# A change to a kernel

A Trainium2 kernel in raw Bass. Each change is traced through the code before it is run; then its result is given, and at the end why.

## The inputs

From the reference program:

~~~python
D_MODEL = 1024
BATCH = 1
SEQ = 512
DEPTH = 2
N_META = 16
GRID_W = 64
Q_BLOCK = 128
HEAD_DIM = 64
A_HEADS = D_MODEL // 256
A_VDIM = 2 * HEAD_DIM
B_HEADS = D_MODEL // 128
B_KV_HEADS = 2
C_HEADS = D_MODEL // 64
C_KV_HEADS = 2
WINDOW = 128
D_FF = 4 * D_MODEL
REL_BUCKETS = 32
REL_MAX_DIST = 128
REL_HEADS = A_HEADS + C_HEADS
ROPE_THETA = 10000.0
ROPE_AXIS_DIM = HEAD_DIM // 2
EPS = 1e-6
NEG_INF = -1e30
N_EVEN = (DEPTH + 1) // 2
N_ODD = DEPTH // 2
A_Q = A_HEADS * 2 * HEAD_DIM
A_K = A_HEADS * 2 * HEAD_DIM
A_V = A_HEADS * A_VDIM
B_Q = B_HEADS * HEAD_DIM
B_K = B_KV_HEADS * HEAD_DIM
B_V = B_KV_HEADS * HEAD_DIM
EVEN_SPLITS = (A_Q, A_Q + A_K, A_Q + A_K + A_V, A_Q + A_K + A_V + B_Q, A_Q + A_K + A_V + B_Q + B_K)
EVEN_IN = A_Q + A_K + A_V + B_Q + B_K + B_V
EVEN_MIX = A_HEADS * A_VDIM + B_HEADS * HEAD_DIM
C_Q = C_HEADS * HEAD_DIM
C_K = C_KV_HEADS * HEAD_DIM
ODD_SPLITS = (C_Q, C_Q + C_K)
ODD_IN = C_Q + 2 * C_K
ODD_MIX = C_HEADS * HEAD_DIM
def setup_inputs(seed=0):
    out = dict(first_inputs(seed))
    for name, value in second_inputs(seed + 1).items():
        if name != "x":
            out[name + "_2"] = value
    return out
def setup_inputs(seed=0):
    import zlib
    import numpy as np
    out = dict(_drawn_inputs(seed))
    spreads = {}
    factors = {'qk_norm': 8.0,
     'sinks': 8.0,
     'g_mix_2': 3.339,
     'a_re_2': 200.0,
     'a_im_2': 77.696,
     'log_dt_2': 95.704,
     'b_re_2': 148.32,
     'b_im_2': 155.528,
     'c_re_2': 154.752,
     'c_im_2': 137.104,
     'g_ffn_2': 3.1}
    for name, (base, spread) in spreads.items():
        noise = np.random.default_rng([zlib.crc32(name.encode()), seed]).standard_normal(out[name].shape)
        drawn = base * np.exp(spread * noise) if base else spread * noise
        out[name] = __import__('jax').numpy.asarray(drawn.astype(out[name].dtype))
    for name, factor in factors.items():
        out[name] = (out[name] * factor).astype(out[name].dtype)
    return out
~~~

## The kernel

This version passes the check below. Parts that the changes do not touch are left out, as marked.

~~~python
from contextlib import ExitStack, contextmanager
import math
import numpy as np
import concourse.bass as bass
from concourse import mybir
F32 = mybir.dt.float32
F32R = mybir.dt.float32r
I32 = mybir.dt.int32
ALU = mybir.AluOpType
ACT = mybir.ActivationFunctionType
AX_X = mybir.AxisListType.X
ds = bass.ds
P = 128
D_MODEL = 1024
SEQ = 512
N_META = 16
LEN = SEQ + N_META
HALF = LEN // 2
LEAD = 512 - HALF
DT = D_MODEL // P
# ... lines 21 to 29 left out
BIAS_W = 928
# ... lines 31 to 33 left out
BAND_W = LEAD_2 + 3 * P
FIRST_W = LEAD_2 + 2 * P
# ... lines 36 to 42 left out
SUPER = 8
GROUPS_HEADS = [(g, hd) for g in range(3) for hd in range(4)]
# ... lines 45 to 50 left out
def shape_constants():
# ... lines 52 to 63 left out
    rows = np.concatenate([np.repeat(np.arange(8), 64), np.zeros(N_META)]).astype(np.float32)
    cols = np.concatenate([np.tile(np.arange(64), 8), np.zeros(N_META)]).astype(np.float32)
# ... lines 66 to 80 left out
    def __init__(self, eng, sems, split=False):
        self.split = split
        self.eng, self.sems, self.n, self.i, self.per = eng, sems, {}, None, {}
    def at(self, name, back=0):
        v = self.n.get(name, 0) - back
        assert v > 0, name
        if self.i is None or not self.per.get(name, 0):
            return v
        v = self.i * self.per[name] + v
        if self.split:
            v = self.eng.to_reg(v)
            self.eng.wait_ge(self.sems[name], 1)
        return v
    def due(self, name, back=0):
        return self.n.get(name, 0) > back
    def up(self, name, by=1):
        self.saw(name, by)
        return by
    def saw(self, name, by=1):
        self.n[name] = self.n.get(name, 0) + by
    @contextmanager
    def loop(self, turns, per):
        before = dict(self.n)
# ... lines 104 to 117 left out
    out = {"full0": tiles // 2, "full1": tiles // 2, "stored0": tiles // 2, "stored1": tiles // 2,
           "hi": n, "lo": n, "unit_used": n - tiles}
# ... lines 120 to 123 left out
    def __init__(self, name, step, steps, body, peel=0, tail=0, order=None, **more):
        self.order = order
        self.name, self.step, self.steps, self.body, self.peel = name, step, steps, body, peel
# ... lines 127 to 132 left out
        self.tiles, self.units = len(step) * body, units.pop()
# ... lines 134 to 136 left out
        at = self.peel * self.body
# ... lines 138 to 152 left out
def transposed_blocks_program(nc, a, out):
# ... lines 154 to 189 left out
    for n, (g, hd) in enumerate(GROUPS_HEADS):
# ... lines 191 to 222 left out
    with ctx:
        def sb(stack, name, shape, dt=F32):
            return stack.enter_context(nc.sbuf_tensor(name, shape, dt))[tuple(slice(None) for _ in shape)]
# ... lines 226 to 229 left out
        ident = sb(ctx, "ident", [P, P])
# ... lines 231 to 243 left out
        eps, lam_neg, subln, eps_sq = (small[:, n:n + 1] for n in range(4))
# ... lines 245 to 250 left out
        with ExitStack() as s:
            probs_1 = sb(s, "probs_1", [P, RING, 2, LEN])
            probsT_1 = sb(s, "probsT_1", [P, 2, 2, 4, P])
            square_a = sb(s, "square_a", [P, 2, P])
        sb(ctx, "hn_space", [P, 2 * DT * LEN])
        with ExitStack() as s:
            qkv_e = sb(s, "qkv_e", [P, 18, LEN])
            mix_e_hi = sb(s, "mix_e_hi", [P, DT, LEN], F32R)
            mix_e_lo = sb(s, "mix_e_lo", [P, DT, LEN], F32R)
            vtok_e = sb(s, "vtok_e", [P, 5, 5 * P])
            bias_a = sb(s, "bias_a", [P, 4, BIAS_W])
            kx_e = sb(s, "kx_e", [P, 2, LEN])
            zeros = sb(s, "zeros", [P, LEN])
# ... lines 264 to 269 stand in the diff
            rot_e = sb(s, "rot_e", [P, 5, LEN])
            root_e = sb(s, "root_e", [P, 2, LEN])
        with ExitStack() as s:
            sb(s, "pad_x", [P, 34 * LEN])
            xin = sb(s, "xin", [P, 4, D_MODEL])
            meta_in = sb(s, "meta_in", [N_META, D_MODEL])
            rows = sb(s, "rows", [P, P])
# ... lines 277 to 309 left out
        with ExitStack() as s:
            qkv_o = sb(s, "qkv_o", [P, 10, LEN])
            sb(s, "align_o", [P, 96])
            mix_o_hi = sb(s, "mix_o_hi", [P, DT, SEQ], F32R)
            mix_o_lo = sb(s, "mix_o_lo", [P, DT, SEQ], F32R)
# ... lines 315 to 318 left out
            keys_o = sb(s, "keys_o", [P, 2, 2 * BAND_W + 2 * FIRST_W])
# ... lines 320 to 372 left out
        acc = [ctx.enter_context(nc.psum_tensor(f"acc{b}", [P, 2, 512], F32))[:, :, :] for b in range(2)]
        both = ctx.enter_context(nc.psum_tensor("tps", [P, 2, 512], F32))[:, :, :]
        tps = [both[:, b, :] for b in range(2)]
        ops_ = [ctx.enter_context(nc.psum_tensor(f"ops{b}", [P, 512], F32))[:, :] for b in range(2)]
        bias_d = nc.dram_tensor("bias_d", [20, N_REL], F32).ap()
        band_d = nc.dram_tensor("band_d", [20, 512], F32).ap()
        bias_a_d = nc.dram_tensor("bias_a_d", [4, P, BIAS_W], F32).ap()
# ... lines 380 to 385 left out
        sems = {n: ctx.enter_context(nc.semaphore(n)) for n in (
# ... lines 387 to 395 left out
            "hidden_full", "hidden_hi", "hidden_lo",
            "gate", "gated", "mixed_hi", "mixed_lo",
            "negmax", "exp", "recip", "eps_rows", "scaled", "probs", "p_full", "p_stored", "metas",
# ... lines 399 to 405 stand in the diff
            "result", "result_last", "rstd_tok", "out_act", "out_dve", "done")}
        block = ctx.enter_context(nc.Block())
        rstd_tok = stat[:, 0, 0:4]
# ... lines 409 to 412 left out
        flat = [t.rearrange("p f n -> p (f n)") for t in acc]
        flat_t = both.rearrange("p f n -> p (f n)")
        acc1 = [t[:, LEAD:LEAD + LEN] for t in flat]
# ... lines 416 to 430 left out
        def q_cols(t):
            return (P * t, P) if t < 4 else (SEQ, N_META)
        class Pair:
            joint = False
            def turned_metas(self, bank):
                first, n = (1 if self.differ else 0), (1 if self.differ or self.joint else 2)
                at = (1 + first) * self.nq
                rows = 2 * N_META if self.joint else N_META
                return rows, slice(first, first + n), bank[0:rows, at:at + n * self.nq].rearrange(
# ... lines 440 to 449 stand in the diff
                return self.sums[:, o:o + 1] if self.differ else st[:, 2 + o:3 + o]
        def halves(k, own, other, c, n):
            return [(own if o == k else other)[64 * o:64 * o + 64, c:c + n] for o in range(2)]
        def dense_pair(t, q, keys, meta):
            p = Pair()
# ... lines 455 to 499 stand in the diff
            WINDOWS.append((at, lo * P, (hi - lo) * P))
            at += LEAD_2 + (hi - lo) * P
        for i in range(8):
            for t in range(4):
                p = Pair()
                c0, p.nq = q_cols(t)
                lo, hi = max(t - 1, 0), min(t + 2, 4)
# ... lines 507 to 519 stand in the diff
            g = GROUPS_HEADS[n][0]
            return [g == 0 and b > 0 for b in range(4)]
        def wide(b, prev):
            return 2 * P if prev else P
        def bc(t, n):
            return bass.AP(t.tensor, t.offset, [list(x) for x in t.ap] + [[0, n]])
        def start(eng):
            T = Tally(eng, sems, split=eng is nc.scalar or eng is nc.sync)
            T.ring = {"": 0, "t_": 0, "o_": 0}
            T.unit, T.has_tiles = 0, eng is not nc.sync and eng is not nc.gpsimd
# ... lines 530 to 534 left out
        def result(T, kind=""):
# ... lines 536 to 538 left out
        def others(T, kind=""):
# ... lines 540 to 544 left out
        def _(sp):
            T = start(sp)
            def load(dst, src, name):
                sp.dma_start(dst, src).then_inc(sems[name], T.up(name, 16))
# ... lines 549 to 553 left out
            def units(pj, hooks={}, between={}):
                def emit(m0, n):
                    for at in range(n):
                        at = m0 + at
                        m = pj.order[at] if pj.order else at
                        for t, tl in enumerate(pj.step):
                            for w, c0, k0, kt, _, *more in tl:
# ... lines 561 to 563 left out
                                cols = slice(m * P + c0, m * P + c0 + P) if isinstance(m, int) else ds(m * P + c0, P)
# ... lines 565 to 574 left out
            def setup_loads():
# ... lines 576 to 584 left out
                for j in range(CHUNK):
                    with nc.allow_non_contiguous_dma(reason="512 numbers, once"):
                        load(d_chunk[16 * j:16 * j + 16, :], a["d_skip_2"][0].rearrange("g c -> c g"), "lam")
            def swap_heads():
                T.saw("swap_ready", 5)
                sp.wait_ge(sems["swap_ready"], T.at("swap_ready"))
                for q in range(4):
                    r = 32 * q
                    load(rot_e[r:r + 16], qkv_e[r + 16:r + 32, 12:17, :], "rot_in")
                    load(rot_e[r + 16:r + 32], qkv_e[r:r + 16, 12:17, :], "rot_in")
            def bias_a_load():
# ... lines 596 to 601 stand in the diff
                     bass.AP(band_d.tensor, band_d.offset + (4 + hs) * 512 + (P - 1, 2 * P - 1)[n % 2],
                             [[512, 4], [-1, P], [1, w]]), "bands_out")
            def ssm_loads():
                T.saw("vecs")
                sp.wait_ge(sems["vecs"], T.at("vecs"))
                load(rows2[0:16, :], a["a_re_2"][0].rearrange("(j g) p -> j (g p)", g=2), "ssm_par")
                load(rows2[32:48, :], a["a_im_2"][0].rearrange("(j g) p -> j (g p)", g=2), "ssm_par")
                load(ldt[64:80, :], a["log_dt_2"].rearrange("a (j g) -> (a j) g", g=2), "ssm_par")
                for ri, n in enumerate(("re", "im")):
                    load(b_in[:, ri], a[f"b_{n}_2"][0].rearrange("(j g) p c -> (g p) j c", g=2), "ssm_par")
# ... lines 612 to 619 left out
            def bias_c_load(n):
                if n == 0:
                    T.saw("rstd", 3)
                    sp.wait_ge(sems["rstd"], T.at("rstd"))
                    sp.wait_ge(sems["lead_out"], T.at("lead_out"))
                    sp.wait_ge(sems["bands_out"], T.at("bands_out"))
# ... lines 626 to 630 left out
            def rest_of_x():
                load_x(1)
                sp.wait_ge(sems["x_rest"], T.at("x_rest"))
# ... lines 634 to 654 left out
            def ends_load(ri):
                for k in (0, 1):
                    if ri == 0:
                        T.saw(f"ends_out{k}", 4 * 16)
                        sp.wait_ge(sems[f"ends_out{k}"], T.at(f"ends_out{k}"))
# ... lines 660 to 662 left out
            def load_p():
                T.saw("rstd")
                sp.wait_ge(sems["rstd"], T.at("rstd"))
# ... lines 666 to 670 left out
            for q in (1, 3):
                T.saw("out_dve")
                sp.wait_ge(sems["out_dve"], T.at("out_dve"))
                load(out[q * P:(q + 1) * P, :], out_sb[:, q, :], "done")
        @block.gpsimd
        def _(pool):
# ... lines 677 to 682 left out
            def lows(first, end):
                n = first
# ... lines 685 to 687 left out
                turns = (end - n) // 4
                with T.loop(turns, {"hi": 4, "lo": 4}):
                    for s in range(4):
                        low(s, s % 2)
                for n in range(n + 4 * turns, end):
# ... lines 693 to 699 stand in the diff
                        nc.gpsimd.tensor_scalar(a.dest, a.dest, a.squares, None, ALU.mult).then_inc(
                            sems["scaled"], T.up("scaled"))
                    T.saw("recip")
                    pool.wait_ge(sems["recip"], T.at("recip"))
                    st = stat[0:p.nq, s % RING]
                    S = probs_1[0:p.nq, s % RING, 0, 0:p.width]
                    nc.gpsimd.tensor_scalar(S, S, st[:, 4:5], None, ALU.mult).then_inc(
                        sems["scaled"], T.up("scaled"))
            before_even_out = even_in.count + even_last.count + 1
            before_odd_out = sum(x.count for x in order[:order.index(odd_out)]) + 1
            lows(0, before_even_out)
            normalise(B_PAIRS)
            lows(before_even_out, before_odd_out)
            normalise(C_PAIRS)
            lows(before_odd_out, N_UNITS)
        @block.tensor
        def _(pe):
            T = start(pe)
            mm = nc.tensor.matmul
            def open_(kind=""):
                b = take(T, kind)
                if T.due(f"{kind}stored{b}"):
                    pe.wait_ge(sems[f"{kind}stored{b}"], T.at(f"{kind}stored{b}"))
# ... lines 723 to 754 left out
            def unit_ahead(src, parts, wait_for):
                x_hi, x_lo, width = src
# ... lines 757 to 770 left out
            def unit(b, kt, k0, src, first, last, ready=None, again=False, ahead=None, begun=None):
                x_hi, x_lo, width = src
# ... lines 773 to 799 left out
            def project(pj, source=None, ready=None, after_first=None, after={}, after_tile=None, ahead=None, begun=None):
# ... lines 801 to 803 left out
                def emit(m0, n):
                    for m in range(n):
                        for t, tl in enumerate(pj.step):
# ... lines 807 to 812 left out
                            for u, (w, c0, k0, kt, src, *_) in enumerate(tl):
                                last = u == len(tl) - 1
# ... lines 815 to 848 left out
            def attend(pairs, metaT, fill, drain):
# ... lines 850 to 852 left out
                def scores(s):
                    p = pairs[s]
                    if s and pairs[s - 1].differ and not p.differ:
                        T.saw("kswap_in", 5 * 16)
                        pe.wait_ge(sems["kswap_in"], T.at("kswap_in"))
                        T.saw("vmeta_in", 32)
                        pe.wait_ge(sems["vmeta_in"], T.at("vmeta_in"))
                    free = 2 * s if p.wide else 2 * s - 2
                    if s == 0:
                        for kind in ("stored0", "stored1"):
# ... lines 863 to 874 stand in the diff
                        for kind in ("t_stored0", "t_stored1"):
                            pe.wait_ge(sems[kind], T.at(kind))
                    pe.wait_ge(sems["probs"], probs_0 + s + 1)
                    if not p.differ:
                        pe.wait_ge(sems["scaled"], scaled_0 + p.scaled)
# ... lines 880 to 882 left out
                    unit = ident[0:p.nq, 0:p.nq]
                    _, which, to = p.turned_metas(ops_[p.b])
                    if p.joint:
                        both_heads = probs_1[0:p.nq, s % RING].rearrange("p o n -> p (o n)")
                        nc.tensor.transpose(to[:, 0, :], both_heads[:, SEQ:SEQ + 2 * N_META], unit)
                    for o in (1,) if p.differ else (0, 1):
                        S = probs_1[0:p.nq, s % RING, o, :]
                        if not p.joint:
# ... lines 891 to 911 stand in the diff
                        turn(s - LAG)
                    if 0 <= s - LAG - 1 < n:
                        values(s - LAG - 1)
# ... lines 915 to 1004 left out
            def head_sums(n):
                def sums():
# ... lines 1007 to 1041 left out
            pe.wait_ge(sems["kswap_in"], T.at("kswap_in"))
# ... lines 1043 to 1048 left out
            def chunk_ends():
# ... lines 1050 to 1053 left out
                for ri, kind in ((0, "t_"), (1, "o_")):
                    for f in range(2):
                        b = open_(kind)
                        bank = (tps, ops_)[ri][b]
# ... lines 1058 to 1098 left out
                pe.wait_ge(sems["roped"], T.at("roped"))
# ... lines 1100 to 1223 left out
        def _(act):
# ... lines 1225 to 1245 left out
            def project(pj, duty=None, own=(), first=None):
                at_first = [first]
                last = []
# ... lines 1249 to 1275 left out
            def stored(b):
# ... lines 1277 to 1280 left out
            def squares(m, n, second, fresh=None):
# ... lines 1282 to 1329 left out
            def attend(pairs, metaT):
                n, last_square, ring_0 = len(pairs), None, T.ring["o_"]
                stored_0, full_0 = (T.n.get(k, 0) for k in ("s_stored", "p_full"))
                def squares_of(s):
                    a, b = pairs[s], (ring_0 + s) % 2
                    act.wait_ge(sems[f"o_stored{b}"], T.at(f"o_stored{b}", 1))
                    fn(square_a[0:a.nq, s % 2, :], a.dest, ACT.Square, accum_out=a.squares).then_inc(
                        sems["head_sums"], T.up("head_sums"))
                def exponentials(s, o):
                    p = pairs[s]
                    st = stat[0:p.nq, s % RING]
                    S = probs_1[0:p.nq, s % RING, o, 0:p.width]
                    act.wait_ge(sems["s_stored"], stored_0 + 2 * s + o + 1)
                    fn(S, S, ACT.Exp, bias=st[:, o:o + 1], scale=-1.0, accum_out=p.den(st, o)).then_inc(
                        sems["exp"], T.up("exp"))
                def copies(s):
                    p = pairs[s]
                    act.wait_ge(sems["p_full"], full_0 + s + 1)
                    first, k = 1 if p.differ else 0, len(p.tiles[0])
# ... lines 1349 to 1356 stand in the diff
                        src, dst = (x.rearrange("p o k q -> p o (k q)") for x in (src, dst))
                    elif p.differ:
                        src, dst = (x.rearrange("p o k q -> p (o k) q") for x in (src, dst))
                    fn(dst, src, ACT.Copy).then_inc(sems["p_stored"], T.up("p_stored"))
                for s in range(n + LAG):
# ... lines 1362 to 1371 left out
                    if last_square and s == last_square + 2:
                        T.saw("eps_rows")
                        act.wait_ge(sems["eps_rows"], T.at("eps_rows"))
                        fn(dens[:, 3], dens[:, 3], ACT.Sqrt, bias=zeros[:, 0:1], scale=1.0 / 128).then_inc(
# ... lines 1376 to 1378 left out
            def tokens_first(vtok, places):
                for c in places:
                    b = result(T, "t_")
                    act.wait_ge(sems[f"t_full{b}"], T.at(f"t_full{b}"))
                    fn(vtok[:, 0:4, c:c + P], tps[b].rearrange("p (s q) -> p s q", q=P), ACT.Copy).then_inc(
# ... lines 1384 to 1386 left out
                    fn(vtok[0:N_META, 4, c:c + P], tps[b][0:N_META, 0:P], ACT.Copy).then_inc(
# ... lines 1388 to 1407 left out
            fn(small[:, 6:7], eps, ACT.Sqrt).then_inc(sems["metas"], T.up("metas"))
# ... lines 1409 to 1438 left out
            def token_stats():
                for out in (rstd[:, 0:SEQ], rstd[:, SEQ:LEN]):
                    b = result(T, "o_")
                    act.wait_ge(sems[f"o_full{b}"], T.at(f"o_full{b}"))
                    fn(out, ops_[b][:, 0:out.shape[1]], ACT.Copy).then_inc(sems[f"o_stored{b}"], T.up(f"o_stored{b}"))
                T.saw("rstd")
            def even_duty(m, s, t, b):
                if m <= 4:
                    stored(b)
                    fn(sq[:, m % 2, :], qkv_e[:, 12 + m, :], ACT.Square).then_inc(
                        sems["head_square"], T.up("head_square"))
                if 1 <= m <= 5:
                    x = m - 1
                    if x >= 2:
                        T.saw("swap_ready")
                        act.wait_ge(sems["swap_ready"], T.at("swap_ready"))
                    for c, w in ((0, HALF), (HALF, HALF)):
                        o = result(T, "o_")
                        act.wait_ge(sems[f"o_full{o}"], T.at(f"o_full{o}"))
                        fn(root_e[:, x % 2, c:c + w], ops_[o][:, 0:w], ACT.Sqrt, bias=eps,
                           scale=1.0 / 64).then_inc(sems[f"o_stored{o}"], T.up(f"o_stored{o}"))
# ... lines 1460 to 1467 left out
                if m == 2:
                    act.wait_ge(sems["bias_out"], T.at("bias_out"))
                    dma(bias_a_d, bass.AP(bias_d.tensor, bias_d.offset + P - 1, [[N_REL, 4], [-1, P], [1, BIAS_W]]),
# ... lines 1471 to 1477 stand in the diff
                    value_rows()
                if m == 8:
# ... lines 1480 to 1482 left out
                if m == 15:
                    act.wait_ge(sems["bias_out"], T.at("bias_out"))
                    T.saw("roped")
                    act.wait_ge(sems["roped"], T.at("roped"))
# ... lines 1487 to 1501 left out
            def mlp(i, *more):
                for half in range(2):
                    def hidden(m, s, t, b):
# ... lines 1505 to 1508 left out
                        fn(tile((mid_hi, mr_hi)[i], m), x, ACT.Copy).then_inc(
# ... lines 1510 to 1557 left out
                    act.wait_ge(sems["sink_key"], T.at("sink_key"))
                for at, k0, n in WINDOWS[2 * m:2 * m + 2]:
                    fn(keys_o[:, 0, at:at + LEAD_2], k_o[:, SEQ:SEQ + LEAD_2], ACT.Copy).then_inc(
                        sems["keys_packed"], T.up("keys_packed"))
                    fn(keys_o[:, 0, at + LEAD_2:at + LEAD_2 + n], k_o[:, k0:k0 + n], ACT.Copy).then_inc(
                        sems["keys_packed"], T.up("keys_packed"))
            def query_duty(m, s, t, b):
                if m == 0:
                    act.wait_ge(sems["keys_packed"], T.at("keys_packed"))
                    swap_keys(keys_o[:, 1, :], keys_o[:, 0, :])
                    T.saw("cleared", 2)
                    act.wait_ge(sems["cleared"], T.at("cleared"))
                    tokens_first(vtok_o, (0,))
                if m == 6:
                    fn(small[:, 6:7], small[:, 6:7], ACT.Exp, scale=0.0).then_inc(sems["metas"], T.up("metas"))
# ... lines 1573 to 1603 left out
                    act.wait_ge(sems["roped"], T.at("roped"))
# ... lines 1605 to 1611 left out
            def group_exponentials(n):
                g, hd = GROUPS_HEADS[n]
                for b, prev in enumerate(group_keys(n)):
# ... lines 1615 to 1617 left out
                    S = probs_2[:, b, 0:wide(b, prev)]
# ... lines 1619 to 1656 left out
                act.wait_ge(sems["weights"], T.at("weights"))
# ... lines 1658 to 1661 left out
                act.wait_ge(sems["weights"], T.at("weights"))
# ... lines 1663 to 1788 left out
                        fn(small[:, 6:7], eps, ACT.Sqrt).then_inc(sems["metas"], T.up("metas"))
# ... lines 1790 to 1808 left out
        def _(dve):
            T = start(dve)
            v = nc.vector
            def step(ins):
                ins.then_inc(sems["dve"], T.up("dve"))
                dve.wait_ge(sems["dve"], T.at("dve"))
# ... lines 1815 to 1867 left out
                    dve.wait_ge(sems["bias_in"], T.at("bias_in"))
# ... lines 1869 to 1871 left out
            def odd_keys(m, s, t, b):
                dve.wait_ge(sems[f"full{b}"], T.at(f"full{b}"))
                to = qkv_o[:, DT + 1, :] if m else k_o[:, 0:LEN]
# ... lines 1875 to 1896 left out
            def attend(pairs, last_unit):
                n = len(pairs)
                turned_0, full_0 = T.n.get("p_full", 0), [T.n.get(f"s_full{o}", 0) for o in range(2)]
                def tops(s):
# ... lines 1901 to 1903 left out
                    for o in range(2):
                        dve.wait_ge(sems[f"s_full{o}"], full_0[o] + s + 1)
                        bank = flat[o][:, LEAD:] if p.wide else acc[s % 2][:, o, :]
                        v.tensor_tensor_reduce(probs_1[0:p.nq, s % RING, o, 0:p.width], bank[0:p.nq, 0:p.width],
                                               p.bias[o], 1.0, 3e38, ALU.add, ALU.min,
                                               stat[0:p.nq, s % RING, o:o + 1]).then_inc(
                            sems["s_stored"], T.up("s_stored"))
                def shares(s):
# ... lines 1912 to 1915 left out
                    if not p.differ:
                        v.reciprocal(st[:, 4:6], st[:, 2:4]).then_inc(sems["recip"], T.up("recip"))
                        dve.wait_ge(sems["recip"], T.at("recip"))
                        S = probs_1[0:p.nq, s % RING, 1, 0:p.width]
                        v.tensor_scalar(S, S, st[:, 5:6], None, ALU.mult).then_inc(sems["probs"], T.up("probs"))
                        return
                    S = [probs_1[0:p.nq, s % RING, o, 0:p.width] for o in range(2)]
                    step(v.reciprocal(st[:, 5:6], p.den(st, 1)))
                    step(v.scalar_tensor_tensor(st[:, 6:7], st[:, 5:6], lam_neg[0:p.nq], p.den(st, 0), ALU.mult, ALU.mult))
                    v.scalar_tensor_tensor(S[1], S[1], st[:, 6:7], S[0], ALU.mult, ALU.add).then_inc(
                        sems["probs"], T.up("probs"))
                def outputs(s):
# ... lines 1928 to 1941 stand in the diff
                last_output = None
                for s in range(n + LAG + 1):
                    if 0 <= s - LAG - 1 < n:
                        outputs(s - LAG - 1)
                        if pairs[s - LAG - 1].differ and not pairs[s - LAG].differ:
# ... lines 1947 to 1953 left out
                    if last_output and s == last_output + 2:
# ... lines 1955 to 1957 left out
                        v.tensor_tensor(dens[:, 3], dens[:, 3], dens[:, 2], ALU.add).then_inc(
                            sems["eps_rows"], T.up("eps_rows"))
                    if last_output and s == last_output + 4:
                        T.saw("head_norms")
                        dve.wait_ge(sems["head_norms"], T.at("head_norms"))
                        v.reciprocal(dens[:, 3], dens[:, 3]).then_inc(sems["head_norms"], T.up("head_norms"))
# ... lines 1964 to 2213 left out
            for _ in range(2):
                b = others(T, "o_")
                dve.wait_ge(sems[f"o_stored{b}"], T.at(f"o_stored{b}"))
# ... lines 2217 to 2220 left out
            def even_tile(m, s, t, b):
# ... lines 2222 to 2225 left out
                elif x < 8:
                    dve.wait_ge(sems[f"full{b}"], T.at(f"full{b}"))
                    v.tensor_tensor(qkv_e[:, x, 0:N_META], acc1[b][:, SEQ:LEN], rstd[:, SEQ:LEN], ALU.mult).then_inc(
                        sems["dve"], T.up("dve"))
                    store(v.tensor_tensor(qkv_e[:, x, N_META:LEN], real(acc1[b]), real(rstd), ALU.mult), b)
                else:
                    by_rstd(qkv_e)(x, s, t, b)
                if m == 0:
                    gain_products()
                    bias_rows((0, 512))
# ... lines 2236 to 2242 stand in the diff
                    for _ in range(2):
                        o = others(T, "o_")
                        dve.wait_ge(sems[f"o_stored{o}"], T.at(f"o_stored{o}"))
                    step(v.reciprocal(root_e[:, x % 2, :], root_e[:, x % 2, :]))
                    g = gains[:, 64:65] if x < 4 else gains[:, 65:66]
                    q = qkv_e[:, 12 + x, :]
                    v.scalar_tensor_tensor(q, q, g, root_e[:, x % 2, :], ALU.mult, ALU.mult).then_inc(
                        sems["swap_ready"], T.up("swap_ready"))
                if m == 7:
                    lambdas()
                if 9 <= m <= 13:
                    if m == 9:
                        T.saw("rope_in", 16)
                        dve.wait_ge(sems["rope_in"], T.at("rope_in"))
                        T.saw("rot_in", 8 * 16)
                        dve.wait_ge(sems["rot_in"], T.at("rot_in"))
# ... lines 2259 to 2262 left out
                    if m == 13:
                        ins.then_inc(sems["roped"], T.up("roped"))
# ... lines 2265 to 2270 left out
                    step(v.tensor_scalar(lam_neg, lam_neg, -LAM_INIT, None, ALU.add))
                if m == 14:
                    T.saw("bias_out", 32)
# ... lines 2274 to 2281 stand in the diff
            def last_keys():
                T.saw("hi")
                T.saw("lo")
# ... lines 2285 to 2287 left out
                k = qkv_e[:, 7, :]
                c = HALF - N_META
                v.tensor_tensor(k[:, 0:N_META], flat_t[:, 512 + c:512 + HALF], rstd[:, SEQ:LEN], ALU.mult).then_inc(
# ... lines 2291 to 2335 left out
            v.memset(k_o[:, LEN:LEN + 16], 0.0).then_inc(sems["sink_key"], T.up("sink_key"))
            for t in (vtok_o[:, 4, :], metaT_o[:]):
                v.memset(t, 0.0).then_inc(sems["cleared"], T.up("cleared"))
# ... lines 2339 to 2371 left out
            def scan():
                S = state[:, :, :, 1:].rearrange("p r j (c i) -> p r j c i", i=SUPER)
# ... lines 2374 to 2386 left out
                first = [repeat(a_pow[:, ri, :, 0], [2], 1, [SUPER]) for ri in range(2)]
# ... lines 2388 to 2395 left out
                carry = [bc(S[:, ri, :, 0:n, n], n) for ri in range(2)]
# ... lines 2397 to 2444 left out
                dve.wait_ge(sems["rot_in"], T.at("rot_in"))
                dve.wait_ge(sems["stored0"], T.at("stored0"))
                dve.wait_ge(sems["stored1"], T.at("stored1"))
                x = qkv_2[0:32, n % 2, 0:2, :]
                v.tensor_tensor(x, x, rot_s[:], ALU.subtract).then_inc(sems["roped"], T.up("roped"))
            def group_tops(n):
                g, hd = GROUPS_HEADS[n]
# ... lines 2452 to 2470 left out
            def group_outputs(n):
                g, hd = GROUPS_HEADS[n]
# ... lines 2473 to 2533 left out
                    sems["weights"], T.up("weights"))
# ... lines 2535 to 2544 left out
                    sems["weights"], T.up("weights"))
# ... lines 2546 to 2550 left out
            def combine(part):
                for n in (2 * part, 2 * part + 1):
                    hd, g = n // 3, n % 3
# ... lines 2554 to 2751 left out
~~~

## The check

Each version is built for the chip and then run in the instruction-level simulator with its race detector on. The run must end, and the outputs must be finite and agree with the reference within bounds. A version can fail by a data race, a semaphore race, a deadlock, NaN or inf, wrong values, a read of memory that it has not written, or a refusal by the build. The simulator fills memory that was never written with NaN and refuses most reads of bytes that still belong to an earlier tile. The race detector takes semaphore waits and drains, with what follows from them, as order. Queue order serves between TensorE's matmuls and transposes, except in the row-tile case below; on another engine it does not order a compute instruction's write after an earlier compute instruction's read, whatever the distance. It also counts as data races, when nothing orders them, two engines on one PSUM bank and 32-partition quadrant, reads included; two matmuls from different row tiles of one tiling mode into one bank and quadrant; and two Pool instructions in which different Q7 cores both read or both write the same 16 partitions, the cores being counted from each operand's start partition. A wait on an engine's compute instruction covers its earlier compute instructions. Most reads of SBUF or PSUM bytes last written under another tensor's name are refused, padding included.

## Change 1, to the kernel above

~~~diff
--- before.py
+++ after.py
@@ -264,6 +264,8 @@
             dens = sb(s, "dens", [P, 4, 5, 4])
             vm_e = sb(s, "vm_e", [P, 2, P])
             metaT_e = sb(s, "metaT_e", [P, 2, 2, P])
+            q_meta = sb(s, "q_meta", [P, 5 * P])
+            bias_m = sb(s, "bias_m", [P, LEN])
         with ExitStack() as s:
             sb(s, "pad_e", [P, 18 * LEN])
             rope = sb(s, "rope", [P, 2, LEN])
@@ -399,7 +401,7 @@
             "dve", "act",
             "ident_in", "head_norms", "head_sums", "consts", "ends_out0", "ends_out1", "x_in", "x_rest", "meta_in", "vec_in", "vecs", "ssm_par", "ssm_tab", "ssm_out", "ssm_kern",
             "bias_rows", "bias_out", "bias_a_out", "bands_out", "lead_out", "bias_in", "lam", "lam_sum", "tok_root", "diag",
-            "sink_key", "cleared", "rope_in", "swap_ready", "rot_in", "roped", "kswap_in", "keys_packed", "vmeta_in",
+            "sink_key", "cleared", "rope_in", "swap_ready", "rot_in", "roped", "kswap_in", "keys_packed", "vmeta_in", "q_metas",
             "mixer_ready", "h_scaled", "pos_in", "tab_in", "u_ready", "u_out", "u_in", "state_in", "scanned",
             "y_gated", "y_ready", "y_split", "square2", "sumsq2", "attended", "weights", "share_hi", "share_lo", "sel_round", "p_in", "p_split",
             "s_full0", "s_full1", "s_stored", "combined", "group_exp",
@@ -440,10 +442,9 @@
                     "p (o q) -> p o q", o=n)
             def carried(self, bank):
                 at = 4 * P - len(self.carry) * P
-                for tiles in self.carry:
-                    for a, hd, c in tiles:
-                        yield a, bank[:, at:at + a.nq], hd, slice(c, c + a.nq)
-                        at += a.nq
+                for a in self.carry:
+                    yield a, bank[:, at:at + P]
+                    at += P
             differ = False
             carry = ()
             def den(self, st, o):
@@ -455,45 +456,81 @@
             c0, p.nq = q_cols(t)
             p.wide, p.width = True, LEN
             p.q = [q[64 * o:64 * o + 64, c0:c0 + p.nq] for o in range(2)]
-            p.keys = [(c, HALF, keys(c, HALF)) for c in (0, HALF)]
+            p.products = [(o, slice(0, p.nq), c, HALF, p.q[o], keys(c, HALF)[o], True, True)
+                          for c in (0, HALF) for o in range(2)]
             p.meta = meta
             p.tiles = [[x + P * k for k in range(4)] for x in ((0, N_META) if meta else (N_META, N_META))]
             return p
         out_a = qkv_e[:, 8:12, :].rearrange("p a b -> p (a b)")[:, 0:16 * P].rearrange("p (n d) -> p n d", d=P)
         A_PAIRS = []
         for hd in range(4):
-            for t in range(5):
+            for t in range(4):
                 p = dense_pair(t, qkv_e[:, hd, :], lambda c, n, hd=hd: [
                     qkv_e[64 * o:64 * o + 64, 4 + hd, c:c + n] for o in range(2)], 0)
-                c0 = 384 - P * t if t < 4 else 400
+                c0 = 384 - P * t
                 p.differ = True
-                p.sums, p.squares = dens[0:p.nq, 0:2, t, hd], dens[0:p.nq, 3, t, hd:hd + 1]
-                p.bias = [bias_a[0:p.nq, hd, c0:c0 + LEN]] * 2
-                p.v = [[vtok_e[:, k, hd * P:(hd + 1) * P] for k in range(4)] + [vtok_e[:, 4, hd * P:(hd + 1) * P]]]
-                p.dest = out_a[:, 4 * hd + t, :] if t < 4 else qkv_e[0:N_META, 17, hd * P:(hd + 1) * P]
+                p.sums, p.squares = dens[:, 0:2, t, hd], dens[:, 3, t, hd:hd + 1]
+                p.bias = [bias_a[:, hd, c0:c0 + LEN]] * 2
+                p.v = [[vtok_e[:, k, hd * P:(hd + 1) * P] for k in range(5)]]
+                p.dest = out_a[:, 4 * hd + t, :]
+                p.blocks = [(slice(0, P), slice(0, P))]
+                p.mixed = [x[:, hd, P * t:P * t + P] for x in (mix_e_hi, mix_e_lo)]
+                p.part = lambda x: x
                 A_PAIRS.append(p)
+        A_METAS = Pair()
+        A_METAS.wide, A_METAS.width, A_METAS.nq, A_METAS.differ, A_METAS.meta = True, LEN, P, True, 0
+        A_METAS.products = [(o, slice(0, P), c, HALF, q_meta[64 * o:64 * o + 64, hd * P:hd * P + P],
+                             qkv_e[64 * o:64 * o + 64, 4 + hd, c:c + HALF], hd == 0, hd == 3)
+                            for c in (0, HALF) for hd in range(4) for o in range(2)]
+        A_METAS.tiles = [[N_META + P * k for k in range(4)]] * 2
+        A_METAS.sums, A_METAS.squares = dens[:, 0:2, 4, 0], dens[:, 3, 4, 0:1]
+        A_METAS.bias = [bias_m[:]] * 2
+        A_METAS.v = [[vtok_e[:, k, 0:4 * P] for k in range(5)]]
+        A_METAS.dest = qkv_e[:, 17, 0:P]
+        A_METAS.blocks = [(slice(32 * hd, 32 * hd + 32), slice(hd * P, hd * P + P)) for hd in range(4)]
+        A_METAS.mixed = [x[:, 0:4, SEQ:LEN] for x in (mix_e_hi, mix_e_lo)]
+        A_METAS.part = lambda x: x.rearrange("p (h m) -> p h m", m=32)[:, :, 0:N_META]
         B_PAIRS = []
         for i in range(4):
-            for t in range(5):
+            for t in range(4):
                 p = dense_pair(t, qkv_e[:, 12 + i, :], lambda c, n, i=i: [
                     kx_e[0:64, 0, c:c + n] if i // 2 else qkv_e[0:64, 16, c:c + n], kx_e[64:128, 1 - i // 2, c:c + n]], SEQ)
                 p.joint = True
-                p.bias = [zeros[0:p.nq, :]] * 2
+                p.bias = [zeros[:]] * 2
                 vc = 512 + 64 * (i // 2)
                 p.v = [[vtok_e[:, k, vc:vc + 64] for k in range(4)] + [vm_e[:, i // 2, 64 * o:64 * o + 64]]
                        for o in range(2)]
-                c0 = q_cols(t)[0]
-                p.dest = (mix_e_hi[:, 4 + i, c0:c0 + p.nq], mix_e_lo[:, 4 + i, c0:c0 + p.nq])
+                p.sums_of = [(o, slice(64 * o, 64 * o + 64), slice(0, P), slice(0, P)) for o in range(2)]
+                p.part = lambda x: x
+                p.dest = [x[:, 4 + i, P * t:P * t + P] for x in (mix_e_hi, mix_e_lo)]
                 B_PAIRS.append(p)
-        A_TILES = [[(A_PAIRS[5 * hd + t], hd, P * t)] for hd in range(4) for t in range(4)]
-        A_TILES.append([(A_PAIRS[5 * hd + 4], hd, SEQ) for hd in range(4)])
-        for j in range(6, 20):
-            n = 1 if j % 5 < 4 else 3
-            B_PAIRS[j].carry, A_TILES = A_TILES[:n], A_TILES[n:]
-        assert not A_TILES
+        B_METAS = Pair()
+        B_METAS.wide, B_METAS.width, B_METAS.nq, B_METAS.meta = True, LEN, P, SEQ
+        B_METAS.products = []
+        for o in range(2):
+            q = q_meta[:, 4 * P + 64 * o:4 * P + 64 * o + 64]
+            even, odd = (kx_e if o else qkv_e)[0:64, 0 if o else 16, :], kx_e[64:128, 1 - o, :]
+            for c, w in ((0, HALF), (HALF, SEQ - HALF), (SEQ, N_META)):
+                B_METAS.products += [(o, slice(0, 64), c, w, q[0:64], even[:, c:c + w], True, True),
+                                     (o, slice(64, 128), c, w, q[64:128],
+                                      odd[:, (c + N_META) % LEN:(c + N_META) % LEN + w], True, True)]
+        B_METAS.tiles = [[P * k for k in range(4)]] * 2
+        B_METAS.bias = [zeros[:]] * 2
+        B_METAS.v = [[vtok_e[:, k, 512 + 64 * o:576 + 64 * o] for k in range(5)] for o in range(2)]
+        B_METAS.sums_of = [(o, slice(64 * x, 64 * x + 64), slice(64 * x, 64 * x + 32), slice(64 * o, 64 * o + 32))
+                           for o in range(2) for x in range(2)]
+        B_METAS.part = lambda x: x.rearrange("p (v c) -> p v c", v=2)[:, :, 0:32].rearrange(
+            "p v (j m) -> p v j m", j=2)
+        B_METAS.dest = [x[:, 4:8, SEQ:LEN].rearrange("p (v j) m -> p v j m", j=2) for x in (mix_e_hi, mix_e_lo)]
+        waiting = A_PAIRS[:15] + [A_METAS, A_PAIRS[15]]
+        A_PAIRS.insert(12, A_METAS)
+        B_PAIRS.insert(12, B_METAS)
+        for j, n in zip(range(6, 17), (1, 2, 2, 2, 2, 2, 1, 2, 1, 1, 1)):
+            B_PAIRS[j].carry, waiting = waiting[:n], waiting[n:]
+        assert not waiting
         scaled = 0
         for p in A_PAIRS + B_PAIRS:
-            p.scaled = scaled = scaled + (0 if p.differ else 1) + sum(len(tiles) for tiles in p.carry)
+            p.scaled = scaled = scaled + (0 if p.differ else 1) + len(p.carry)
         C_PAIRS, WINDOWS, at = [], [], 0
         for t in range(4):
             lo, hi = max(t - 1, 0), min(t + 2, 4)
@@ -507,13 +544,16 @@
                 n = (hi - lo) * P
                 p.wide, p.width = False, LEAD_2 + n
                 p.q = [qkv_o[64 * o:64 * o + 64, i, c0:c0 + p.nq] for o in range(2)]
-                p.keys = [(0, p.width, halves(i // 4, keys_o[:, 0, :], keys_o[:, 1, :], WINDOWS[t][0], p.width))]
+                keys = halves(i // 4, keys_o[:, 0, :], keys_o[:, 1, :], WINDOWS[t][0], p.width)
+                p.products = [(o, slice(0, P), 0, p.width, p.q[o], keys[o], True, True) for o in range(2)]
                 b0 = BAND_W if t == 0 else 0
                 p.bias = [bias_c[:, 2 * i + o, b0:b0 + p.width] for o in range(2)]
                 p.meta, p.tiles = 0, [[LEAD_2 + P * k for k in range(hi - lo)]] * 2
                 vc = 64 * (i // 4)
                 p.v = [[vtok_o[:, k, vc:vc + 64] for k in range(lo, hi)] + [vtok_o[:, 4, vc:vc + 64]]] * 2
-                p.dest = (mix_o_hi[:, i, c0:c0 + P], mix_o_lo[:, i, c0:c0 + P])
+                p.sums_of = [(o, slice(64 * o, 64 * o + 64), slice(0, P), slice(0, P)) for o in range(2)]
+                p.part = lambda x: x
+                p.dest = [x[:, i, c0:c0 + P] for x in (mix_o_hi, mix_o_lo)]
                 p.scaled = len(C_PAIRS) + 1
                 C_PAIRS.append(p)
         def group_keys(n):
@@ -596,6 +636,10 @@
                 T.saw("bias_a_out", 16)
                 sp.wait_ge(sems["bias_a_out"], T.at("bias_a_out"))
                 load(bias_a[:], bias_a_d.rearrange("h p c -> p h c"), "bias_in")
+                T.saw("cleared", 4)
+                sp.wait_ge(sems["cleared"], T.at("cleared"))
+                for hd in range(4):
+                    load(bias_m[32 * hd:32 * hd + N_META, :], bias_a_d[hd, 0:N_META, 400:400 + LEN], "bias_in")
             def spread_bands(n):
                 hs, at, w = 4 * (n // 2), (0, 3 * P)[n % 2], (3 * P, 2 * P)[n % 2]
                 load(bands_d[hs:hs + 4, :, at:at + w],
@@ -693,7 +737,7 @@
                     low(n % 4, n % 2)
             def normalise(pairs):
                 for s, p in enumerate(pairs):
-                    for a, _, hd, _ in p.carried(ops_[0]):
+                    for a, _ in p.carried(ops_[0]):
                         if not T.n.get("head_norms"):
                             T.saw("head_norms", 2)
                             pool.wait_ge(sems["head_norms"], T.at("head_norms"))
@@ -863,12 +907,16 @@
                             pe.wait_ge(sems[kind], T.at(kind))
                     if free > 0:
                         pe.wait_ge(sems["s_stored"], stored_0 + free)
-                    for x, (c, w, keys) in enumerate(p.keys):
-                        for o in range(2):
-                            bank = flat[o][:, LEAD:] if p.wide else acc[s % 2][:, o, :]
-                            ins = mm(bank[0:p.nq, c:c + w], p.q[o], keys[o], start=True, stop=True)
-                            if x == len(p.keys) - 1:
-                                ins.then_inc(sems[f"s_full{o}"], T.up(f"s_full{o}"))
+                    if p is A_METAS:
+                        T.saw("q_metas", 2)
+                        pe.wait_ge(sems["q_metas"], T.at("q_metas"))
+                    left = [sum(x[0] == o for x in p.products) for o in range(2)]
+                    for o, rows, c, w, q, keys, first, last in p.products:
+                        bank = flat[o][:, LEAD:] if p.wide else acc[s % 2][:, o, :]
+                        ins = mm(bank[rows, c:c + w], q, keys, start=first, stop=last)
+                        left[o] -= 1
+                        if not left[o]:
+                            ins.then_inc(sems[f"s_full{o}"], T.up(f"s_full{o}"))
                 def turn(s):
                     p = pairs[s]
                     if s == 0:
@@ -891,21 +939,25 @@
                             nc.tensor.transpose(to[:, o - which.start, :], S[:, p.meta:p.meta + N_META], unit)
                         for k, c in enumerate(p.tiles[o]):
                             ins = nc.tensor.transpose(tps[o][:, k * P:k * P + p.nq], S[:, c:c + P], unit)
-                    for a, to, _, _ in p.carried(ops_[p.b]):
-                        ins = nc.tensor.transpose(to, a.dest, ident[0:a.nq, 0:a.nq])
+                    for a, to in p.carried(ops_[p.b]):
+                        ins = nc.tensor.transpose(to, a.dest, ident[:])
                     ins.then_inc(sems["p_full"], T.up("p_full"))
                 def values(s):
                     p = pairs[s]
                     pe.wait_ge(sems["p_stored"], copied_0 + s + 1)
                     b, last = p.b, len(p.tiles[0])
-                    for k in range(last + 1):
-                        for o in (1,) if p.differ else (0, 1):
-                            x = probsT_1[:, s % 2, o, k, 0:p.nq] if k < last else (
-                                metaT[:, s % 2, 0 if p.joint else o, 0:p.nq])
-                            if p.differ:
-                                ins = mm(ops_[b][0:p.nq, 0:P], x, p.v[0][k], start=k == 0, stop=k == last)
-                            else:
-                                ins = mm(ops_[b][64 * o:64 * o + 64, 0:p.nq], p.v[o][k], x, start=k == 0, stop=k == last)
+                    def weights(o, k):
+                        return probsT_1[:, s % 2, o, k, :] if k < last else metaT[:, s % 2, 0 if p.joint else o, :]
+                    if p.differ:
+                        for k in range(last + 1):
+                            v = p.v[0][k]
+                            ins = mm(ops_[b][:, 0:v.shape[1]], weights(1, k), v, start=k == 0, stop=k == last)
+                    else:
+                        for sums in (p.sums_of[n:n + 2] for n in range(0, len(p.sums_of), 2)):
+                            for k in range(last + 1):
+                                for o, rows, queries, to in sums:
+                                    ins = mm(ops_[b][rows, to], p.v[o][k], weights(o, k)[:, queries],
+                                             start=k == 0, stop=k == last)
                     close(ins, b, "o_")
                 for s in range(n + LAG + 1):
                     if 0 <= s - LAG < n:
@@ -1349,8 +1401,8 @@
                     b = others(T, "o_")
                     rows, which, meta = p.turned_metas(ops_[b])
                     fn(metaT[0:rows, s % 2, which, 0:p.nq], meta, ACT.Copy).then_inc(sems["metas"], T.up("metas"))
-                    for _, x, hd, c in p.carried(ops_[b]):
-                        fn(mix_e_hi[:, hd, c], x, ACT.Copy, scale=subln).then_inc(sems["metas"], T.up("metas"))
+                    for a, x in p.carried(ops_[b]):
+                        fn(a.mixed[0], a.part(x), ACT.Copy, scale=subln).then_inc(sems["metas"], T.up("metas"))
                     src = both.rearrange("p o (k q) -> p o k q", q=P)[:, first:, 0:k, 0:p.nq]
                     dst = probsT_1[:, s % 2, first:, 0:k, 0:p.nq]
                     if p.nq == P:
@@ -1471,7 +1523,7 @@
                         "bias_a_out")
                 if 6 <= m <= 10:
                     if m == 6:
-                        T.saw("cleared", 3)
+                        T.saw("cleared", 4)
                         act.wait_ge(sems["cleared"], T.at("cleared"))
                     tokens_first(vtok_e, ((4, 0, 1, 2, 3)[m - 6] * P,))
                 if m == 11:
@@ -1928,14 +1980,16 @@
                     p = pairs[s]
                     b = result(T, "o_")
                     dve.wait_ge(sems[f"o_full{b}"], T.at(f"o_full{b}"))
-                    O = ops_[b][:, 0:p.nq]
                     if p.differ:
-                        v.tensor_copy(p.dest, ops_[b][0:p.nq, 0:P]).then_inc(sems[f"o_stored{b}"], T.up(f"o_stored{b}"))
+                        for rows, cols in p.blocks:
+                            ins = v.tensor_copy(p.dest[rows], ops_[b][rows, cols])
+                        ins.then_inc(sems[f"o_stored{b}"], T.up(f"o_stored{b}"))
                     else:
                         hi, lo = p.dest
+                        O = p.part(ops_[b][:, 0:P])
                         step(v.tensor_copy(hi, O))
-                        for _, x, hd, c in p.carried(ops_[b]):
-                            v.scalar_tensor_tensor(mix_e_lo[:, hd, c], x, subln, mix_e_hi[:, hd, c].bitcast(F32),
+                        for a, x in p.carried(ops_[b]):
+                            v.scalar_tensor_tensor(a.mixed[1], a.part(x), subln, a.mixed[0].bitcast(F32),
                                                    ALU.mult, ALU.subtract).then_inc(sems["dve"], T.up("dve"))
                         v.tensor_tensor(lo, O, hi.bitcast(F32), ALU.subtract).then_inc(
                             sems[f"o_stored{b}"], T.up(f"o_stored{b}"))
@@ -2236,7 +2290,7 @@
                 if m == 1:
                     bias_rows((1024,))
                     band_rows()
-                    for t in (vtok_e[:, 4, :], vm_e[:], metaT_e[:]):
+                    for t in (vtok_e[:, 4, :], vm_e[:], metaT_e[:], bias_m[:]):
                         v.memset(t, 0.0).then_inc(sems["cleared"], T.up("cleared"))
                 if 1 <= m <= 5:
                     x = m - 1
@@ -2274,8 +2328,15 @@
                     dve.wait_ge(sems["bias_out"], T.at("bias_out"))
                     v.memset(zeros[:], 0.0).then_inc(sems["dve"], T.up("dve"))
                     v.memset(dens[:], 1.0).then_inc(sems["dve"], T.up("dve"))
+                    step(v.memset(q_meta[:], 0.0))
+                    v.tensor_copy(q_meta[:, 4 * P:].rearrange("p (v c) -> p v c", v=2)[:, :, 0:32].rearrange(
+                        "p v (j m) -> p v j m", j=2),
+                        qkv_e[:, 12:16, SEQ:LEN].rearrange("p (v j) m -> p v j m", j=2)).then_inc(
+                        sems["q_metas"], T.up("q_metas"))
             project(even_in, even_tile)
-            T.saw("bias_in", 16)
+            v.tensor_copy(bass.AP(q_meta.tensor, q_meta.offset, [list(q_meta.ap[0]), [P + 32, 4], [1, N_META]]),
+                          qkv_e[:, 0:4, SEQ:LEN]).then_inc(sems["q_metas"], T.up("q_metas"))
+            T.saw("bias_in", 5 * 16)
             dve.wait_ge(sems["bias_in"], T.at("bias_in"))
             for _ in range(10):
                 others(T, "t_")
~~~

### Trace

1. Hunks, in order.
- SBUF: `q_meta` [P, 640] and `bias_m` [P, 528] join the even stack after `metaT_e`. A new semaphore is `q_metas`.
- `carried`: yields `(a, bank[:, at:at+P])`, always 128 wide.
- Pairs: `products`, `sums_of`, `part`, `blocks` and `mixed` replace `keys` and the 16-row pairs. `A_METAS` and `B_METAS` are each inserted at index 12. Carries are re-dealt and C pairs are adapted.
- SP: a wait on `cleared` 4, then four `bias_m` loads on `bias_in`.
- Pool: unpacking only.
- PE: `scores`, `turn` and `values` are rewritten.
- ACT: carried copies use `part`; the `cleared` count goes from 3 to 4.
- DVE: `outputs`, the `bias_m` memset, the `q_meta` fill, and a `bias_in` wait of 80.

2. Query layout for A. The DVE AP `[[P + 32, 4], [1, N_META]]` puts head hd at column 128·hd + 32·hd. Head 3 lands at 480..495, inside 512. The slice `hd*P:hd*P + P` therefore holds real queries in columns 32hd..32hd+15 and zeros elsewhere. Four matmuls accumulate with `hd == 0` as start and `hd == 3` as stop, so each row gets only its own head's product.

3. Could the accumulation groups clear each other? The order is c, hd, o. For o=0, c=0 the columns are LEAD=248 to 512, one bank; c=264 gives 512..776, the next bank. Row tile 0 goes to `flat[0]` and row tile 64 to `flat[1]`, so four banks hold one group at a time. The `s_stored` wait of 2s (24 at s=12) frees both tiles first. This closes.

4. B_METAS scores. The pieces are (0,264), (264,248) and (512,16), at bank columns 248..512, 512..760 and 760..776; none crosses a bank. The odd keys are read at (c+16)%528, giving 16, 280 and 0. That matches the odd layout with metas first, as the joint pairs' tiles at `N_META` show. Rows 0:64 come from row tile 0 and rows 64:128 from row tile 64, both in `flat[o]`. Is that a row-tile collision? They lie in different 32-partition quadrants, and the check counts two row tiles only in one bank and quadrant. Each piece starts and stops by itself, so a later `first_mm` clears only bits. The 64-column stationary includes zero columns, so all 128 rows are written.

5. Completion counts. `left[o]` reaches zero once per o, so `s_full0` and `s_full1` each rise once per pair, as `full_0[o] + s + 1` needs. The A_METAS wait is `q_metas` 2, one from each DVE copy. B_METAS comes later on the same queue.

6. Who orders the `q_meta` fills? At m=14 `step(v.memset(q_meta[:], 0.0))` waits, which also covers earlier DVE instructions, the rope of tiles 12..15 at m=9..12 included. The A copy after `project(even_in, even_tile)` reads tiles 0..3 at SEQ:LEN. The duties place tiles 12..16 at m=0..4 and the value tiles next, by `(4, 0, 1, 2, 3)[m - 6]`. If tiles 0..3 follow in number order at m=10..13, that step covers them. The order line is left out, so this remains a small doubt.

7. Key 7 is now needed at pair 12 instead of pair 15. `last_keys` reads `flat_t`, and `turn` at s == 0 waits for both `t_stored` before using tps. That precedes score 12 on PE for any small LAG, so the key is written in time.

8. `bias_m`. DVE clears `vtok_e[:, 4]`, `vm_e`, `metaT_e` and `bias_m`: four increments, and SP and ACT both count four. SP then loads rows 0:16 of each head at columns 400..928, the old t=4 slice, with `bias_a_out` already waited for. Total on `bias_in` is 5·16, waited for in full. Unused rows have score 0 plus bias 0, hence a finite uniform softmax. `dens` is memset to 1.0, so unused slots stay finite.

9. `turn` and the ops bank. For A_METAS the metas sit at 256:384, and values write 0:512 over them. Values wait for `p_stored`, which ACT raises after its meta copy, so the read is over. B_METAS is not joint: metas at 128:384, and its single carry at 384:512. Joint pairs hold metas at 128:256 and at most two carries at 256:512. No overlap.

10. Stale `metaT_e` rows. An earlier joint pair leaves rows 16:32 in slot 0, and B_METAS overwrites only rows 0:16. Do they leak? Its k=4 value is `vtok_e[:, 4, ...]`, whose rows from 16 up were memset to zero, so finite stale values contribute 0. A_METAS uses slot 1 against the same zero rows.

11. Values. A_METAS is N=512, one bank. B_METAS runs o=0 in both column tiles over k=0..4 into columns 0:32, then o=1 into 64:96. The first group has ended when the second clears the bits, and the two column tiles are different quadrants.

12. Outputs. Four copies take blocks (32hd rows, hd·128 columns), each staying in its quadrant; the increment on the last covers the others. B `part` gives [p, 2, 2, 16] matching `mix[:, 4:8, SEQ:LEN]` as (v j) m. For carried A_METAS, transposed columns 32h+m go to `mix[:, 0:4, SEQ:LEN]`, matching step 2.

13. Carries. The counts 1,2,2,2,2,2,1,2,1,1,1 sum to 17, and `waiting` holds 15+2. Index 12 is B_METAS with one. `p.scaled` adds one for each non-differ pair plus its carries, as Pool increments: carried first, then S. The first carry remains at B index 6, so the `head_norms` timing relative to A's end is unchanged.

14. Overlay and space. `bias_m` is cleared at m=1, at bytes that the left-out allocations of the input stack may use. `zeros` waits for `bias_out` before its memset; `bias_m` does not. The deciding allocations are not printed. Growth is 4672 bytes and the total cannot be formed.

15. Every printed count, layout and bank assignment agrees. The riskiest new access is the 64-row tile pair into one bank in B_METAS, closed by `slice(0, 64)` against `slice(64, 128)`. Residual doubt lies in the unseen overlay under `bias_m` and the projection order. The forecast is a pass.

Verdict before the run: it passes the check (chance of passing: 75 in 100).

### Result

The version failed with a data race.

~~~text
RaceCondition: Single-core race (core 0)
READ(qkv_e) without proper synchronization with prior op WRITE(qkv_e) which is DVE instruction #95, but this READ is only synchronized with DVE instructions through #91.
Prior Instruction I-15227 : DVE TensorScalarPtr wait:S[full0]>=9 out=[dt.float32@qkv_e_set+1584:[[9504, 128], [1, 528]]] in=[dt.float32@acc0_set+248:[[1024, 128], [1, 528]], -0.125, dt.float32@rstd_set:[[528, 128], [1, 528]]] op0=AluOpType.mult reverse0=False op1=AluOpType.mult reverse1=False apply_transpose=False is_tensor_scalar_addr=False is_scalar_tensor_tensor=True is_tensor_tensor_scan=False negate_second_output=False  update:S[stored0]++1
Current Instruction I-15228 : DVE TensorCopy out=[dt.float32@q_meta_set:[[640, 128], [160, 4], [1, 16]]] in=[dt.float32@qkv_e_set+512:[[9504, 128], [528, 4], [1, 16]]]  update:S[q_metas]++1
~~~

## Trying a fix

The prior line is DVE #95: it waits for full0 >= 9, writes qkv_e from 1584 = 3 * 528, that is tile 3, and raises stored0. The current line is the change's A-query copy right after `project(even_in, even_tile)`; it reads [[528, 4], [1, 16]] from 512, columns 512 to 527 of tiles 0 to 3. DVE is ordered only through #91, likely the `step(v.memset(q_meta[:], 0.0))` of m == 14, so tile 3 is written after the step on which trace step 6 relied. DVE queue order is no completion. A repair has to wait for #95 before the copy. Its own stored0 increment serves, and covers earlier tiles as well. The copy for B reads tiles 12 to 15 behind the m == 14 step and needs nothing.

~~~diff
--- before.py
+++ after.py
@@ -2335,4 +2335,5 @@
                         sems["q_metas"], T.up("q_metas"))
             project(even_in, even_tile)
+            dve.wait_ge(sems["stored0"], T.at("stored0"))
             v.tensor_copy(bass.AP(q_meta.tensor, q_meta.offset, [list(q_meta.ap[0]), [P + 32, 4], [1, N_META]]),
                           qkv_e[:, 0:4, SEQ:LEN]).then_inc(sems["q_metas"], T.up("q_metas"))
~~~

The wait names the increment that #95 itself raises, so tile 3 and all earlier DVE writes are complete before the copy reads them. It adds no increment and no space, and it asks for nothing from an engine that waits on DVE. T.at likely counts the last store, as the left-out store helper should. The remaining risk is a second fault in the attention code, which this stop came before: the packed scores, carries or bias rows. Chance of passing: 77 in 100.

The patched version read memory that it had not written, or went out of bounds.

~~~text
RuntimeError: Attempt to read data for sbuf tensor stat (id: 18) accessed memory that's uninitialized
~~~

### A second try, on top of the first

The DVE race is gone; the first patch held, and a fault behind it shows. The message names only stat, no instruction. PE's `scores` tests `pairs[s - 1].differ and not p.differ`, so A and B pairs share one list and one s; ACT and DVE use `s % RING` of it. Pool's `normalise(B_PAIRS)` counts s from 0. Before, 20 A pairs preceded B, which works if RING divides 20, as it likely does. The change leaves 16 + 1 = 17, so DVE writes reciprocals of B pair 0 to slot 17 % RING while Pool reads `st[:, 4:5]` in slot 0. Column 4 is written only for non-differ pairs, hence unwritten there; Pool's S is the wrong slot too. Pool has to start B at len(A_PAIRS). C is likely its own list and keeps 0. Other printed slot and parity uses take s from the shared list.

~~~diff
--- before.py
+++ after.py
@@ -736,6 +736,6 @@
                 for n in range(n + 4 * turns, end):
                     low(n % 4, n % 2)
-            def normalise(pairs):
-                for s, p in enumerate(pairs):
+            def normalise(pairs, ahead=0):
+                for s, p in enumerate(pairs, ahead):
                     for a, _ in p.carried(ops_[0]):
                         if not T.n.get("head_norms"):
@@ -753,5 +753,5 @@
             before_odd_out = sum(x.count for x in order[:order.index(odd_out)]) + 1
             lows(0, before_even_out)
-            normalise(B_PAIRS)
+            normalise(B_PAIRS, len(A_PAIRS))
             lows(before_even_out, before_odd_out)
             normalise(C_PAIRS)
~~~

Pool now takes slot (17 + j) % RING for B pair j, the slot in which DVE puts its reciprocal and its probabilities, so both the stat read and the scaling of S meet written data of the right pair. No semaphore count or space changes, and C keeps its start at 0. What remains is a later fault in the B_METAS products, the carries or a left-out hook that rests on 20 pairs. Chance of passing: 82 in 100.

The patched version passed the check.

The run confirms both patches together; no run tested the Pool hunk without the wait, and nothing was run on a chip. They cure both faults. The wait stops DVE until tile 3 is written and gives up nothing of the change. It names `stored0`, so it holds while the last tile falls in bank 0. That RING divides 20, that C has its own list and that #91 is the m == 14 step were guesses at left-out lines, marked likely.

## Why change 1 failed

The deciding rule is the check's: a DVE read after an earlier DVE instruction's write needs a wait or an explicit drain, and by the Trainium skill's Vector engine page the DRAIN after every DVE instruction does not supply that order. Before the change no printed DVE instruction read tiles 0 to 3 right after `project`; PE read the meta queries straight from `qkv_e`, as pairs of 16 rows.

The second fault has another rule: two engines that share a ring must count the same position, whatever their semaphores say. Pool's wait on `recip` came at the right count, but its `s % RING` pointed elsewhere. The 20 A pairs of the kernel before the change had kept the two counts in step.

For the chip the race is unclear and not run. That page measured stale data where a `tensor_copy` read the tail of a tile just written, but this copy reads elements of other tiles first.

The trace in hindsight. Step 6 went wrong. It placed tiles 0 to 3 "at m=10..13" and left a "small doubt". The message contradicts this: the write of tile 3 waits for `full0` at 9, the ninth tile of bank 0, which is m=16. The printed lines agree with that count: five tiles at m=0..4, five value tiles by `tokens_first` at m=6..10 (one tile later), then keys 4 to 6 and queries 0 to 3 make 17 tiles, ending at m=16. Two tiles therefore follow the `step`, and no printed wait stands between `project` and the copy.

Step 1's "Pool: unpacking only" and step 13's check missed the second fault, which the first try's run exposed. Step 13 compared how many increments Pool makes, and not which slot it takes. `normalise` had no changed index, but the length of the list before `B_PAIRS` had changed. The patched version starts Pool at `len(A_PAIRS)`. Step 15's forecast of a pass falls with these steps.

To carry over. When a DVE instruction added after a loop reads several of the loop's outputs, find the last iteration's write and the semaphore wait that covers it. When a list's length changes, recheck every engine that restarts its own ring index partway through.
